# A change to a kernel

A Trainium2 kernel in Tile. Each change is traced through the code before it is run; then its result is given, and at the end why.

## The inputs

From the reference program:

~~~python
D_MODEL = 1024
BATCH = 1
SEQ = 512
DEPTH = 2
N_EVEN = (DEPTH + 1) // 2
N_ODD = DEPTH // 2
EPS = 1e-6
S5_WIDTH = D_MODEL // 2
S5_GROUP = 16
S5_GROUPS = S5_WIDTH // S5_GROUP
S5_STATE = 64
DT_MIN = 1e-3
DT_MAX = 1e-1
SWA_HEADS = 8
SWA_HEAD_DIM = 64
SWA_WIDTH = SWA_HEADS * SWA_HEAD_DIM
DILATED_CONFIGS = ((128, 1), (512, 4), (2048, 16))
SWA_BLOCK = 128
ROPE_THETA = 10000.0
EVEN_IN = S5_WIDTH + 3 * SWA_WIDTH
EVEN_MIX = S5_WIDTH + SWA_WIDTH
MLSTM_HEADS = 8
MLSTM_HEAD_DIM = D_MODEL // MLSTM_HEADS
MLSTM_WIDTH = MLSTM_HEADS * MLSTM_HEAD_DIM
MLSTM_CHUNK = 64
CONV_WIDTH = 4
ODD_IN = 4 * MLSTM_WIDTH + 2 * MLSTM_HEADS
MLP_HIDDEN = 4 * D_MODEL
kernel_name = 'hybrid_s5_dilated_swa_mlstm_trunk'
~~~

The reference program's inputs, by name, type and shape:

~~~text
x: float32 [1, 512, 1024]
norm_mix_g: float32 [2, 1024]
norm_mlp_g: float32 [2, 1024]
mlp_w1: float32 [2, 1024, 4096]
mlp_w2: float32 [2, 4096, 1024]
ev_w_in: float32 [1, 1024, 2048]
s5_a_re: float32 [1, 32, 64]
s5_a_im: float32 [1, 32, 64]
s5_log_dt: float32 [1, 32]
s5_b_re: float32 [1, 32, 64, 16]
s5_b_im: float32 [1, 32, 64, 16]
s5_c_re: float32 [1, 32, 16, 64]
s5_c_im: float32 [1, 32, 16, 64]
s5_d: float32 [1, 512]
s5_w_glu: float32 [1, 512, 512]
swa_q_g: float32 [1, 64]
swa_k_g: float32 [1, 64]
ev_w_out: float32 [1, 1024, 1024]
od_w_in: float32 [1, 1024, 4112]
od_b_gates: float32 [1, 16]
od_conv_w: float32 [1, 4, 2048]
od_conv_b: float32 [1, 2048]
od_head_g: float32 [1, 1024]
od_w_out: float32 [1, 1024, 1024]
~~~

## The kernel

This version passes the check below. Parts that the changes do not touch are left out, as marked.

~~~python
import math
from contextlib import ExitStack
import numpy as np
import concourse.bass as bass
import concourse.tile as tile
from concourse import mybir
from concourse._compat import with_exitstack
F32 = mybir.dt.float32
F32R = mybir.dt.float32r
I32 = mybir.dt.int32
AF = mybir.ActivationFunctionType
ALU = mybir.AluOpType
AX = mybir.AxisListType
P = 128
T = 512
D = 1024
KT = D // P
EPS = 1e-6
NEG = -1e30
MAGIC = 12582912.0
RSQ = float(0x5F3759DF)
ODD_SEQ = ("z0 v0 N0 g0 v1 v2 v3 q0 c0 k0 q1 s0 k1 n0 q2 s1 k2 n1 o0 h0 q3 s2 k3 n2 o1 h1 q4 s3 k4 n3 "
           "v4 v5 v6 v7 o2 h2 q5 s4 k5 n4 o3 h3 q6 s5 k6 n5 o4 h4 q7 s6 k7 n6 o5 h5 o6 s7 h6 n7 o7 h7")
EVEN_SEQ = ("u0 C0 a0 K0 E0 b0 u1 n0 T0 a2 C1 u2 E1 v0 v1 K1 C2 u3 E2 v2 B0 B1 v3 O0 K2 T1 b2 n2 a1 r0 C3 B2 r2 E3 a3 b1 B3 O1 K3 b3 "
            "h0 n3 h1 G0 n1 h2 h3 T2 h4 X h5 h6 h7 T3 G1 r1 h8 h9 h10 h11 h12 r3 O2 h13 h14 h15 h16 h17 h18 O3 h19 h20 h21 h22 h23 h24 h25 h26 h27 h28 "
            "h29 G2 G3 h30 h31 h32 Y h33 h34 ")
OUT_ORDER = (0, 4, 6, 3, 2, 5, 1, 7)
EXTRA = {"PN": list(range(8)), "QADD": [False, True], "SQL": [False, True], "PPOW": [False, True], "TS": [True]}
class Slab:
    def __init__(self, tiles):
        self.tiles = tiles
        self.pos = [0] * len(tiles)
    def mark(self):
        return list(self.pos)
    def reset(self, m):
        self.pos = list(m)
    def get(self, shape, dt=None):
        n = int(np.prod(shape[1:]))
        for i, t in enumerate(self.tiles):
            if self.pos[i] + n <= T:
                ap = t[:, self.pos[i]:self.pos[i] + n]
                self.pos[i] += n
                if dt is not None:
                    ap = ap.bitcast(dt)
                if len(shape) == 3:
                    ap = ap.rearrange("p (a b) -> p a b", b=shape[2])
                return ap
        raise ValueError("slab")
class Trunk:
    def __init__(self, ctx, tc, a, out, dbg=None, stop=None):
        self.ctx, self.tc, self.nc = ctx, tc, tc.nc
        self.a, self.out, self.dbg, self.stop = a, out, dbg or {}, stop
        self.n = 0
        self.cp = ctx.enter_context(tc.tile_pool(name="cp", bufs=1))
        self.wp = ctx.enter_context(tc.tile_pool(name="wp", bufs=3))
        self.tp = ctx.enter_context(tc.tile_pool(name="tp", bufs=2))
        self.ps = ctx.enter_context(tc.tile_pool(name="ps", bufs=2, space=bass.MemoryType.PSUM))
    def t(self, pool, shape, tag, dt=F32, bufs=None):
        self.n += 1
        kw = {} if bufs is None else {"bufs": bufs}
        return pool.tile(list(shape), dt, tag=tag, name=f"{tag}_{self.n}", **kw)
    def c(self, shape, name, dt=F32):
        return self.t(self.cp, shape, name, dt, 1)
    def tmp(self, tag, shape=(P, T), dt=F32, bufs=2):
        return self.t(self.tp, shape, tag, dt, bufs)
    def skip(self, pool, n):
        self.nc.gpsimd.memset(self.t(pool, (P, n // 4), "skip", F32, 1), 0.0)
    def acc(self):
        return self.t(self.ps, (P, T), "acc", F32, 4)
    def psa(self, shape=(P, T)):
        return self.t(self.ps, shape, "psa", F32, 2)
    def psb(self, shape=(P, T)):
        return self.t(self.ps, shape, "psb", F32, 2)
    def tt(self, o, x, y, op):
        return self.nc.vector.tensor_tensor(out=o, in0=x, in1=y, op=op)
    def mul(self, o, x, y):
        return self.tt(o, x, y, ALU.mult)
    def add(self, o, x, y):
        return self.tt(o, x, y, ALU.add)
    def sub(self, o, x, y):
        return self.tt(o, x, y, ALU.subtract)
    def stt(self, o, x, s, y, op0, op1):
        return self.nc.vector.scalar_tensor_tensor(out=o, in0=x, scalar=s, in1=y, op0=op0, op1=op1)
    def ts(self, o, x, s1, op0, s2=None, op1=None):
        if s2 is None:
            return self.nc.vector.tensor_scalar(out=o, in0=x, scalar1=s1, scalar2=None, op0=op0)
        return self.nc.vector.tensor_scalar(out=o, in0=x, scalar1=s1, scalar2=s2, op0=op0, op1=op1)
    def act(self, o, x, f, bias=0.0, scale=1.0, accum=None):
        kw = {} if accum is None else {"accum_out": accum}
        return self.nc.scalar.activation(o, x, f, bias=bias, scale=scale, **kw)
    def copy_act(self, o, x):
        return self.nc.scalar.activation(o, x, AF.Copy)
    def mm(self, o, l, r, start, stop):
        return self.nc.tensor.matmul(o, l, r, start=start, stop=stop)
    def dma(self, o, i):
        return self.nc.sync.dma_start(out=o, in_=i)
    def dump(self, name, ap):
        if name in self.dbg:
            self.nc.sync.dma_start(out=self.dbg[name], in_=ap)
    AHEAD_DMA = 3
    AHEAD_SPLIT = 2
    RAW_BUFS = 3
    MORE_DMA = 1
    def w_init(self, units):
        self.wp2 = None
        self.units, self.wi, self.wd, self.wsx = units, 0, 0, 0
        self.raw, self.split = {}, {}
    def w_dma(self, n):
        while self.wd < n:
            r = self.t(self.wp, (P, 1024), "wr", F32, self.RAW_BUFS)
            u = self.units[self.wd]
            self.dma(r, u() if callable(u) else u)
            self.raw[self.wd] = r
            self.wd += 1
# ... lines 115 to 127 left out
    def w_next(self):
        self.w_pump()
        u = self.split.pop(self.wi)
        self.wi += 1
        self.w_pump()
        return u
    def mm3(self, acc, wh, wl, ah, al, first, last):
        self.mm(acc, wh, ah, first, False)
        self.mm(acc, wh, al, False, False)
        self.mm(acc, wl, ah, False, last)
    def proj(self, acts, acc=None, first=True, last=True, ks=range(KT), order=None):
        acc = acc if acc is not None else self.acc()
        h, l = self.w_next()
        ks = list(ks)
        order = list(order if order is not None else range(len(ks)))
        for n, i in enumerate(order):
            s = slice(i * P, (i + 1) * P)
            ah, al = acts[ks[i]]
            self.mm3(acc, h[:, s], l[:, s], ah, al, first and n == 0, last and n == len(ks) - 1)
        return acc
    def prep(self, k, gi, sq=True):
        g = self.gain[:, gi, k:k + 1]
        x = self.x[k]
        if k == 0:
            self.hgs = self.t(self.hp, (P, 16, T), "hg", F32R, 1)
        hi, lo = self.hgs[:, k], self.hgs[:, 8 + k]
        self.act(hi, x, AF.Identity, scale=g)
        self.stt(lo, x, g, hi.bitcast(F32), ALU.mult, ALU.subtract)
        self.hg[k] = (hi, lo)
        if sq:
            self.sumsq(k, gi)
    def sumsq(self, k, gi):
        x = self.x[k]
        if gi == 0 and self.SSPE:
            sq = self.tmp("ev", bufs=3)
            self.act(sq, x, AF.Square)
            if k == 0:
                self.ssp = self.psb()
            for b in range(4):
                self.mm(self.ssp[:, b:b + 1], sq[:, b * P:(b + 1) * P], self.onec, k == 0 and b == 0, k == KT - 1 and b == 3)
        elif k == 0:
            self.ss = self.tmp("ss", bufs=1)
            self.act(self.ss, x, AF.Square)
        else:
            sq = self.tmp("ev", bufs=3)
            self.act(sq, x, AF.Square)
            self.add(self.ss, self.ss, sq)
    def rsqrt(self, v, pool, tag):
# ... lines 176 to 182 left out
        for _ in range(3):
# ... lines 184 to 187 left out
    def spread(self, col):
        p = self.psb()
        for b in range(4):
            self.mm(p[:, b * P:(b + 1) * P], col[:, b:b + 1].to_broadcast([P, P]), self.ident, True, True)
        r = self.tmp("r", bufs=1)
        self.copy_act(r, p)
        return r
    def norm_cols(self):
        p, self.ssp = getattr(self, 'ssp', None), None
        if p is None:
            p = self.psb()
            for b in range(4):
                self.mm(p[:, b:b + 1], self.ss[:, b * P:(b + 1) * P], self.onec, True, True)
        self.vc = self.tmp("vc", (P, 4), bufs=1)
        self.ts(self.vc, p[:, 0:4], EPS, ALU.add)
    def norm_finish(self):
        self.norm_cols()
        self.rc = self.rsqrt(self.vc, self.tp, "rc")
        self.r = self.spread(self.rc)
    def norm_finish_sq(self):
        self.norm_cols()
        rc2 = self.tmp("rc2", (P, 4), bufs=1)
        self.nc.vector.reciprocal(out=rc2, in_=self.vc)
        return self.spread(rc2)
    def mlp(self, nxt):
        with self.tc.tile_pool(name="mp", bufs=1) as mp:
            for half in range(2):
                s = []
                for m in range(16):
                    z = self.proj(self.hg)
                    if half == 0 and m == 1:
                        r2 = self.norm_finish_sq()
                    rr = self.tmp("rr")
                    self.act(rr, z, AF.Relu)
                    sh = self.t(mp, (P, T), f"sh{m}", F32R)
                    sl = self.t(mp, (P, T), f"sl{m}", F32R)
                    self.act(sh, rr, AF.Square)
                    sf = self.tmp("sf")
                    self.mul(sf, rr, z)
                    self.sub(sl, sf, sh.bitcast(F32))
                    s.append((sh, sl))
                for m in range(KT):
                    o = self.proj(s, first=True, last=False, ks=range(0, 8))
                    self.proj(s, acc=o, first=False, last=True, ks=range(8, 16))
                    e = self.tmp("ev", bufs=3)
                    self.mul(e, o, r2)
                    self.add(self.x[m], self.x[m], e)
                    if half == 1:
                        self.prep(m, nxt)
    TS_AT = (2, 5, 8, 11, 14, 17, 20, 23)
    def t_sums(self, mp, u):
        q = [self.t(mp, (P, 1024), f"tq{n}", bufs=1) for n in range(4)]
        for n in range(4):
            self.dma(q[n], self.a["w2s"][n, u])
        b11, b12, b21, b22 = q
        self.sub(b11, b12, b11)
        self.sub(b12, b22, b12)
        self.sub(b22, b22, b11)
        self.sub(b21, b22, b21)
        for n, r in ((1, b11), (3, b12), (2, b22), (4, b21)):
            d = self.t(self.dp, (P, 1024), f"T{n}_{u}", bufs=1)
            self.dma(d, r)
            self.tq[n, u] = d
    def x_rows(self, i):
        n, t = i // 4, i % 4
        p = self.psb()
        for k in range(4):
            self.nc.tensor.transpose(p[:, k * P:(k + 1) * P], self.x[4 * n + k][:, t * P:(t + 1) * P], self.ident)
        if n == 0:
            r = self.tmp(("ss", "r", "sf", "sf")[t], bufs=(1, 1, 2, 2)[t])
        else:
            r = self.xt(t)
        self.copy_act(r, p)
        self.xr[t, n] = r
    def s_raw(self, i, k):
        first, second = slice(0, 256), slice(256, 512)
        lo, hi = self.sq[k], self.sq[16 + k]
        return {1: lo[:, first], 2: hi[:, first], 3: hi[:, first], 4: hi[:, second],
                5: lo[:, second], 6: hi[:, second], 7: lo[:, first]}[i]
    def prod_unit(self, mp, i, u, accs):
        h, l = self.w_next()
        for k2 in range(2):
            k = 2 * u + k2
            raw = self.s_raw(i, k)
            sp = self.t(mp, (P, 2, 256), "sp", F32R, 5)
            sh, sl = sp[:, 0], sp[:, 1]
            self.copy_act(sh, raw)
            self.sub(sl, raw, sh.bitcast(F32))
            a, b, c, d = self.s_raw(1, k), self.s_raw(5, k), self.s_raw(2, k), self.s_raw(4, k)
            if i == 1:
                self.sub(a, a, b)
                self.add(b, b, d)
            elif i == 4:
                self.sub(d, d, a)
            elif i == 2:
                self.sub(c, c, d)
            s = slice(k2 * T, (k2 + 1) * T)
            for m in range(2):
                ms = slice(m * P, (m + 1) * P)
                self.mm(accs[m], sh[:, ms], h[:, s], k == 0, False)
                self.mm(accs[m], sh[:, ms], l[:, s], False, False)
                self.mm(accs[m], sl[:, ms], h[:, s], False, k == 15)
    def prod_out(self, i, accs):
        def up(t, n, y, c):
            x = self.xr[t, n]
            self.stt(x, y, c[:, t:t + 1], x, ALU.mult, ALU.add)
            if i in self.DONE[t // 2, n]:
                self.dma(self.out[2 * t + n], x)
        for m in range(2):
            y = accs[m]
            if i == 1:
                e = self.pe[m] = self.tmp(("rA", "rB")[m], bufs=1)
                self.copy_act(e, y)
                up(m, 0, y, self.rc2)
            elif i == 4:
                up(2 + m, 0, y, self.nrc2)
            elif i == 6:
                self.add(self.pe[m], self.pe[m], y)
            elif i == 7:
                v = self.pv[m] = self.tmp(("qs", "qv")[m], bufs=1)
                self.add(v, self.pe[m], y)
                up(2 + m, 0, v, self.rc2)
            elif i == 5:
                self.add(self.pv[m], self.pv[m], y)
                self.add(self.pe[m], self.pe[m], y)
                up(2 + m, 1, self.pv[m], self.rc2)
                up(m, 1, self.pe[m], self.rc2)
            else:
                up(m, 0 if i == 2 else 1, y, self.rc2)
    PRODS = (1, 4, 6, 7, 5, 2, 3)
    DONE = {(0, 0): (2,), (0, 1): (3,), (1, 0): (7,), (1, 1): (5,)}
    def mlp_rows(self):
        self.tq, self.xr, self.pe, self.pv = {}, {}, {}, {}
        with self.tc.tile_pool(name="mp", bufs=1) as mp:
            self.sq = []
            p1 = None
            for m in range(32):
                z = self.proj(self.hg)
                if m == 1:
                    self.norm_cols()
                    rc2 = self.tmp("rc2", (P, 8), bufs=1)
                    self.rc2, self.nrc2 = rc2[:, 0:4], rc2[:, 4:8]
                    self.nc.vector.reciprocal(out=self.rc2, in_=self.vc)
                    self.ts(self.nrc2, self.rc2, -1.0, ALU.mult)
                rr = self.tmp("rr")
                self.act(rr, z, AF.Relu)
                s = self.t(mp, (P, T), f"s{m}")
                self.act(s, rr, AF.Square)
                self.sq.append(s)
                if 2 <= m < 10:
                    self.x_rows(m - 2)
                if m in self.TS_AT:
                    self.t_sums(mp, self.TS_AT.index(m))
                if m > 16 and m % 2:
                    p1 = p1 or [self.psa(), self.psa()]
                    self.prod_unit(mp, 1, (m - 17) // 2, p1)
            self.prod_out(1, p1)
            for i in self.PRODS[1:]:
                accs = [self.acc(), self.acc()]
                for u in range(8):
                    self.prod_unit(mp, i, u, accs)
                self.prod_out(i, accs)
    def rows_units(self):
        a = self.a
        un = []
        for m in range(32):
            un.append(a["w1"][1, m])
            if m > 16 and m % 2:
                un.append(a["w2s"][0, (m - 17) // 2])
        src = {4: 4, 6: 2, 7: 3, 5: 1, 2: None, 3: None}
        for i in self.PRODS[1:]:
            q = src[i]
            for u in range(8):
                if i == 2:
                    un.append(a["w2s"][2, u])
                elif i == 3:
                    un.append(a["w2s"][3, u])
                else:
                    un.append(lambda q=q, u=u: self.tq[q, u])
        return un
    def out_proj(self, acts, gi, order=range(KT)):
        for m in range(KT):
            o = self.proj(acts, order=order)
            self.add(self.x[m], self.x[m], o)
            self.prep(m, gi)
    def exp_acc(self, pool, y, z):
        n = list(z.shape)
        mk = pool.mark()
        k, f, i = pool.get(n), pool.get(n), pool.get(n, I32)
        self.ts(k, z, 1.4426950408889634, ALU.mult, MAGIC, ALU.add)
        self.ts(k, k, MAGIC, ALU.subtract, 127.0, ALU.min)
# ... lines 379 to 391 left out
    def sincos(self, pool, sn, cs, th):
        n = list(th.shape)
        mk = pool.mark()
        k, r, r2, ps, pc, q, aa, bb, e = [pool.get(n) for _ in range(9)]
        self.ts(k, th, 0.6366197723675814, ALU.mult, MAGIC, ALU.add)
        self.ts(k, k, MAGIC, ALU.subtract)
        self.stt(r, k, -1.5703125, th, ALU.mult, ALU.add)
        self.stt(r, k, -4.83751296997070312e-4, r, ALU.mult, ALU.add)
        self.stt(r, k, -7.54978994154e-8, r, ALU.mult, ALU.add)
        self.mul(r2, r, r)
        self.ts(ps, r2, -1.9515295891e-4, ALU.mult, 8.3321608736e-3, ALU.add)
        self.mul(ps, ps, r2)
        self.stt(ps, ps, -1.6666654611e-1, r2, ALU.add, ALU.mult)
        self.mul(ps, ps, r)
        self.add(ps, ps, r)
        self.ts(pc, r2, 2.443315711809948e-5, ALU.mult, -1.388731625493765e-3, ALU.add)
        self.mul(pc, pc, r2)
        self.stt(pc, pc, 4.166664568298827e-2, r2, ALU.add, ALU.mult)
        self.stt(pc, pc, -0.5, r2, ALU.add, ALU.mult)
        self.ts(pc, pc, 1.0, ALU.add)
        self.ts(q, k, 0.25, ALU.mult, MAGIC, ALU.add)
# ... lines 413 to 416 left out
        self.ts(bb, aa, 4.0, ALU.is_equal)
        self.sub(e, e, bb)
        self.ts(bb, aa, 1.0, ALU.is_equal)
        self.mul(bb, bb, q)
        self.mul(aa, pc, e)
        self.mul(cs, ps, bb)
        self.sub(cs, aa, cs)
        self.mul(aa, ps, e)
        self.mul(sn, pc, bb)
        self.add(sn, aa, sn)
        pool.reset(mk)
    def s5_params(self, pool):
        G = 32
        u = lambda name, shape=(P, G): self.t(pool, shape, "s5_" + name)
        lp = Slab([self.tmp("rA", bufs=1), self.tmp("rB", bufs=1), self.tmp("qs", bufs=1)])
        prm = self.prm
        are, aim, ldt = prm[:, 0], prm[:, 1], prm[:, 2]
        w = lambda name, shape=(P, G): lp.get(shape)
        dt = w("dt")
        self.exp_acc(lp, dt, ldt)
# ... lines 437 to 532 left out
    def ypair(self, k):
        return self.t(self.zp, (P, 2, T), f"y{k}", F32R)
    def xt(self, k):
        return self.t(self.cp, (P, T), f"x{k}", F32, 1)
    def s5_rot(self, pool, Q):
        nc = self.nc
        gs = slice(8 * Q, 8 * Q + 8)
        v3 = lambda t: t.rearrange("p (g k) -> p g k", k=64)
        A, S = v3(self.xt(6)), v3(self.xt(7))
# ... lines 542 to 557 left out
        E = self.t(pool, (P, 2, 8, 64), "E", bufs=2)
# ... lines 559 to 563 left out
    def powers(self, pool, Q, o, x1, x2, lr, li, cuts):
        gs = slice(8 * Q, 8 * Q + 8)
        for lo, hi in zip(cuts, cuts[1:]):
            n = hi - lo
            v = lambda l: l[:, lo:hi, gs].rearrange("p i g -> p g i").unsqueeze(3).to_broadcast([P, 8, n, 16])
            xv = lambda x: x.unsqueeze(2).to_broadcast([P, 8, n, 16])
            w = self.t(pool, (P, 8, 4, 16), "w1")
            self.mul(o[:, :, lo:hi], xv(x1), v(lr))
            self.mul(w[:, :, 0:n], xv(x2), v(li))
            self.add(o[:, :, lo:hi], o[:, :, lo:hi], w[:, :, 0:n])
    def s5_pow_b(self, pool, Q):
        B = self.t(pool, (P, 4, 8, 16), "bin", bufs=2)
        self.dma(B, self.a["s5_bc"][Q])
        Z = self.t(pool, (P, 8, 8, 16), "Z")
        self.powers(pool, Q, Z, B[:, 0], B[:, 1], self.lrr, self.lsr, (0, 4, 7))
        self.copy_act(Z[:, :, 7], B[:, 0])
        BT = self.t(pool, (P, 8, P), "BT")
# ... lines 581 to 587 left out
    def s5_pow_c(self, pool, Q):
        B = self.s5b[Q]
        dd = self.t(pool, (P, 2, 16), "dd")
        CG = self.t(pool, (P, 8, 9, 16), "CG", bufs=2)
        self.mul(dd, self.s5d[:, Q].unsqueeze(2).to_broadcast([P, 2, 16]), self.eye.unsqueeze(1).to_broadcast([P, 2, 16]))
        self.powers(pool, Q, CG, B[:, 2], B[:, 3], self.la, self.lb, (0, 3, 6, 9))
        self.s5z[Q] = (CG, dd)
    def s5_mats(self, pool, Q):
        CG, dd = self.s5z.pop(Q)
        b1 = self.s5b.pop(Q).rearrange("p n g c -> p (n g c)")
        KS = self.ypair(Q % 2 + 2).bitcast(F32)[:, 0, 0:2 * P]
        KS3 = KS.rearrange("p (h s) -> p h s", s=P)
        DT = self.DT[Q % 2]
# ... lines 601 to 613 left out
    def s5_lift(self, pool, Q):
        U = self.t(pool, (P, 8, 64), "U", bufs=4)
        d = self.t(self.dp, (8, 16, 8, 64), "dl", bufs=4)
        self.dma(d.rearrange("j c g k -> (c g) j k"), self.ul[Q])
        self.dma(U.rearrange("p g k -> p (g k)"), d.rearrange("j c g k -> (j c) (g k)"))
        self.s5u[Q] = U
    def s5_in(self, pool, Q):
        gs = slice(8 * Q, 8 * Q + 8)
        BT = self.s5bt.pop(Q)
# ... lines 623 to 625 left out
        E = self.s5e.pop(Q)
        U = self.s5u[Q]
# ... lines 628 to 632 left out
        w1 = self.t(pool, (P, T), "wi")
        w2 = self.xt(3)
# ... lines 635 to 639 left out
        W = self.t(pool, (P, T), "W", bufs=2)
        self.nc.vector.tensor_tensor_scan(out=W, data0=rho.rearrange("p g k -> p (g k)"), data1=w1, initial=0.0, op0=ALU.mult, op1=ALU.add)
        x1 = self.t(pool, (P, T), "wi")
# ... lines 643 to 647 left out
        X = self.t(pool, (P, 8, 64), "W", bufs=2)
# ... lines 649 to 653 left out
    def s5_out(self, pool, Q):
        CG, DT = self.s5c.pop(Q)
        U, X = self.s5u.pop(Q), self.s5x.pop(Q)
# ... lines 657 to 661 left out
        Y = self.xt(Q)
# ... lines 663 to 669 left out
    def s5_gelu(self, zp, Q):
        yl = self.s5yl.pop(Q)
        self.act(yl, yl, AF.Gelu_apprx_tanh)
        y = self.ypair(Q)
        gh, gl = y[:, 0], y[:, 1]
        self.copy_act(gh, yl)
        self.sub(gl, yl, gh.bitcast(F32))
        self.yg[Q] = (yl, gh, gl)
    def s5_glu(self, zp):
        acts = [(self.yg[k][1], self.yg[k][2]) for k in range(4)]
        accs = []
# ... lines 681 to 688 left out
        for m in range(4):
# ... lines 690 to 698 left out
            self.mix[m] = (yh, yl)
    def qk_unit(self, i, isk, half, tag, bufs):
        z = self.proj(self.hg)
        s = self.tmp(tag, bufs=bufs)
        self.act(s, z, AF.Square)
        c = (self.kp if isk else self.qp)[2 * i + half]
        self.copy_act(c, z)
        return c, s
    def qk_a(self, i, isk):
        self.qk[i, isk] = [self.qk_unit(i, isk, 0, "ev", 3)]
    def qk_b(self, i, isk):
        (A, sa), (B, sb) = self.qk[i, isk][0], self.qk_unit(i, isk, 1, "rr", 2)
        if self.QADD:
            self.add(sa, sa, sb)
        self.qk[i, isk] = [A, B, (sa,) if self.QADD else (sa, sb)]
# ... lines 714 to 729 left out
    def qk_rot(self, i, isk):
        A, B, _, ye = self.qk.pop((i, isk))
# ... lines 732 to 736 left out
        cc = self.tmp("qv", bufs=1)
# ... lines 738 to 752 left out
        for half, r in ((0, rA), (64, rB)):
            dst = self.kp if isk else self.qp
            for hp in range(2):
                self.dma(dst[2 * i + hp][half:half + 64], r[64 * hp:64 * hp + 64])
    def v_unit(self, acts, accs, u):
        h, l = self.w_next()
        for k2 in range(2):
            k = 2 * u + k2
            ah, al = acts[k]
            s = slice(k2 * T, (k2 + 1) * T)
            for b in range(4):
                bs = slice(b * P, (b + 1) * P)
                self.mm(accs[b], ah[:, bs], h[:, s], k == 0, False)
                self.mm(accs[b], ah[:, bs], l[:, s], False, False)
                self.mm(accs[b], al[:, bs], h[:, s], False, k == KT - 1)
    LAG = 2
    PPOW = True
    TS = True
    SQL = False
    QADD = False
    PN = 5
    EVD = [1]
    SSPE = False
    DTQ = "gpsimd"
    def hgt(self, i):
        return self.ats[:, i]
    def att_init(self):
        self.at_steps = [(h, b) for h in range(8) for b in range(4)]
        self.at_p, self.at_qm, self.at_t, self.at_n = {}, {}, {}, 0
        self.ats = self.t(self.hp, (P, 16, T), "hg", F32, 1)
        m = [self.hgt(13), self.hgt(14), self.hgt(15)]
        self.dma(m[0][:, 0:384], self.a["amask"][:, 0:384])
        self.dma(m[1][:, 0:384], self.a["amask"][:, 384:768])
        self.dma(m[2], self.a["amask"][:, 768:1280])
        self.at_mask = [m[0][:, 0:P], m[0][:, P:3 * P], m[1][:, 0:3 * P], m[2]]
# ... lines 788 to 809 left out
    def att_trans(self, h, b):
        at = self.at_t[h] = self.ats[:, 4 * (h % 2):4 * (h % 2) + 4]
        t = self.psb()
        p = self.at_p.pop((h, b))
        for k in range(b + 1):
            self.nc.tensor.transpose(t[:, k * P:(k + 1) * P], p[:, k * P:(k + 1) * P], self.ident)
        dst, src = at[:, 0:b + 1, b * P:(b + 1) * P], t[:, 0:(b + 1) * P].rearrange("p (k q) -> p k q", q=P)
        if b in self.EVD:
            self.nc.vector.tensor_copy(out=dst, in_=src)
        else:
            self.copy_act(dst, src)
    def att_pv(self, h):
# ... lines 822 to 827 left out
        R = self.psb()
# ... lines 829 to 839 left out
    def att_step(self, i):
        if i == 0:
            self.att_init()
        n = len(self.at_steps)
        if i < n:
            self.att_scores(*self.at_steps[i])
        j = i - self.LAG - 1
        if 0 <= j < n and self.at_steps[j][1] == 3 and self.at_steps[j][0] % 2:
            self.att_pv(self.at_steps[j][0])
        if 0 <= i - self.LAG < n:
            self.att_trans(*self.at_steps[i - self.LAG])
    def even(self):
        nc = self.nc
        self.mix, self.qk = {}, {}
        self.s5b, self.s5bt = {}, {}
        self.s5c, self.s5u, self.s5x, self.s5yl, self.s5e, self.s5z, self.yg, self.ul = {}, {}, {}, {}, {}, {}, {}, {}
        with ExitStack() as es:
            zp = self.zp = es.enter_context(self.tc.tile_pool(name="zp", bufs=1))
            qp = es.enter_context(self.tc.tile_pool(name="qkv", bufs=1))
            self.qp = [self.t(qp, (P, T), f"q{h}") for h in range(4)]
            self.kp = [self.t(qp, (P, T), f"k{h}") for h in range(4)]
            s5s = ExitStack()
            sp = s5s.enter_context(self.tc.tile_pool(name="s5", bufs=1))
            self.DT = [self.t(sp, (P, 8, P), f"DT{i}") for i in range(2)]
            for d in self.DT:
                nc.gpsimd.memset(d, 0.0)
            for k in range(KT):
                if k == self.PN:
                    self.s5_params(sp)
                self.prep(k, 0, not self.SQL)
            if self.SQL:
                for k in range(KT):
                    self.sumsq(k, 0)
            def u_proj(m):
                z = self.proj(self.hg)
                if m == 0:
                    self.norm_finish()
                ul = self.xt(4 + m % 2).rearrange("p (j k) -> p j k", j=8)
                self.mul(ul, z.rearrange("p (k j) -> p j k", j=8), self.r.rearrange("p (k j) -> p j k", j=8))
                self.ul[m] = ul
                self.s5_lift(sp, m)
            accs = []
            def v_step(u):
                if u == 0:
                    accs.extend(self.acc() for _ in range(4))
                self.v_unit(self.hg, accs, u)
                if u == 3:
                    self.V = [self.xt(4), self.xt(5), self.t(qp, (P, T), "V2"), self.t(qp, (P, T), "V3")]
                    for b in range(4):
                        self.act(self.V[b], accs[b], AF.Copy, scale=self.rc[:, b:b + 1])
            def s5_done():
                s5s.close()
                self.ap = es.enter_context(self.tc.tile_pool(name="at", bufs=1))
                self.skip(self.ap, 128)
            def glu():
                self.s5_glu(zp)
                self.x_load((0, 1, 2, 3, 6, 7))
            fn = dict(u=u_proj, v=v_step, C=lambda q: self.s5_pow_b(sp, q), K=lambda q: self.s5_pow_c(sp, q), E=lambda q: self.s5_rot(sp, q),
                      T=lambda q: self.s5_mats(sp, q), B=lambda q: self.s5_in(sp, q), O=lambda q: self.s5_out(sp, q),
                      G=lambda q: self.s5_gelu(zp, q), a=lambda n: self.qk_a(n % 2, n // 2), b=lambda n: self.qk_b(n % 2, n // 2),
                      n=lambda n: self.qk_norm(n % 2, n // 2), r=lambda n: self.qk_rot(n % 2, n // 2),
                      h=self.att_step, X=s5_done, Y=glu)
            for step in EVEN_SEQ.split():
                fn[step[0]](*([int(step[1:])] if len(step) > 1 else []))
            self.x_load((4, 5))
            self.out_proj([self.mix[k] for k in range(8)], 1, OUT_ORDER)
    KS4 = 0.25 * (P ** -0.5)
    def gates(self, mp, z):
# ... lines 908 to 929 left out
        last = lambda ap: c4(ap)[:, :, P - 1]
# ... lines 931 to 945 left out
        self.ts(na[R8], A[R8], -1.0, ALU.mult)
        dsc = self.t(self.dp, (8, 2, T), "scr")
        dsd = self.t(self.dp, (8, 4), "scd")
        self.dma(dsc[:, 0], na[R8])
        self.dma(dsc[:, 1], it[R8])
        self.dma(dsd, dc)
        self.scr = dsc
        self.dec = self.t(mp, (P, 8, 4), "dec")
        self.dma(self.dec.rearrange("p h c -> p (h c)"), dsd.rearrange("h c -> (h c)").unsqueeze(0).to_broadcast([P, 32]))
        wr = self.tmp("ev", bufs=3)
        self.sub(c4(wr), c4(pk), bc(al))
        self.act(pk[32:40], wr[R8], AF.Exp)
        fl = self.tmp("ev", bufs=3)
        self.add(fl[R8], b[R8], A[R8])
        self.act(pk[64:72], fl[R8], AF.Exp, scale=-1.0)
        self.pk = pk
    def gate_cols(self, mp):
        nc, pk = self.nc, self.pk
        p = self.psb()
        for c in range(4):
            nc.tensor.transpose(p[:, c * 72:(c + 1) * 72], pk[:, c * P:(c + 1) * P], self.ident[0:72, 0:72])
        self.col = self.t(mp, (P, 4, 72), "col")
        nc.vector.tensor_copy(out=self.col.rearrange("p c k -> p (c k)"), in_=p[:, 0:288])
    def qk_evac(self, mp, z, ti, tag, bufs):
        zb = self.t(mp, (P, T + 4), "zb", bufs=2)
        self.nc.gpsimd.memset(zb[:, 0:4], 0.0)
        self.mul(zb[:, 4:T + 4], z, self.r)
        c = self.tmp("sf")
        self.act(c, zb[:, 4:T + 4], AF.Identity, bias=self.cvb[:, ti:ti + 1], scale=self.cvw[:, ti, 3:4])
        for j in range(3):
            self.stt(c, zb[:, 1 + j:1 + j + T], self.cvw[:, ti, j:j + 1], c, ALU.mult, ALU.add)
        th = self.tmp("rr")
        self.act(th, c, AF.Tanh, scale=0.5)
        o = self.t(mp, (P, T), tag, bufs=bufs)
        self.stt(o, th, 1.0, c, ALU.add, ALU.mult)
        return o
    def odd(self):
        nc = self.nc
        es = ExitStack()
        mp = es.enter_context(self.tc.tile_pool(name="ml", bufs=1))
        ot = es.enter_context(self.tc.tile_pool(name="mo", bufs=1))
# ... lines 987 to 1000 left out
        self.V = None
        accs = []
        def v_part(u):
            if u % 4 == 0:
                accs[:] = [self.acc() for _ in range(4)]
            self.v_unit(self.hg, accs, u % 4)
            if u % 4 == 3:
                self.V = V = self.t(mp, (P, 4, 4, 129), "V", bufs=1)
                nc.gpsimd.memset(V[:, :, :, 128:129], 1.0)
                for b in range(4):
                    self.act(V[:, b, :, 0:P], accs[b].rearrange("p (h e) -> p h e", e=P), AF.Copy, scale=self.rc[:, b:b + 1])
        def z_part(_):
            z = self.proj(self.hg)
            self.gz = self.tmp("ev", bufs=3)
            self.copy_act(self.gz[0:40], z[0:40])
        def q_part(h):
            z = self.proj(self.hg)
            na = self.t(mp, (P, T), "na", bufs=2)
            it = self.t(mp, (P, T), "it", bufs=2)
            self.dma(na, self.scr[h, 0:1].to_broadcast([P, T]))
            self.dma(it, self.scr[h, 1:2].to_broadcast([P, T]))
            st[h] = dict(na=na, it=it, q=self.qk_evac(mp, z, h, "q", 2))
        def k_part(h):
            z = self.proj(self.hg)
            st[h]["k"] = self.qk_evac(mp, z, 8 + h, "k", 2)
        def s_part(h):
# ... lines 1027 to 1029 left out
            S = self.psa()
            for c in range(4):
                cs = slice(c * P, (c + 1) * P)
                self.mm(S[:, cs], k[:, cs], q[:, cs], True, True)
            KTp = self.psb()
            for c in range(3):
                cs = slice(c * P, (c + 1) * P)
                nc.tensor.transpose(KTp[:, cs], k[:, cs], self.ident)
            dx = self.t(mp, (P, T), "dx", bufs=2)
            for c in range(4):
# ... lines 1040 to 1042 left out
            self.stt(dx, S, self.KS4, dx, ALU.mult, ALU.mult)
            KTs = self.t(mp, (P, 3 * P), "KT", bufs=2)
            self.copy_act(KTs, KTp[:, 0:3 * P])
            qi = self.t(mp, (P, T), "qi")
            self.mul(qi[:, P:T], q[:, P:T], s["it"][:, P:T])
            wV = self.t(mp, (P, 3, 129), "wV", bufs=2)
            for c in range(3):
                self.act(wV[:, c], s["V"][:, c, h % 4], AF.Copy, scale=self.col[:, c, 32 + h:33 + h])
            s.update(dx=dx, KT=KTs, qi=qi, wV=wV)
        def n_part(h):
            s = st[h]
            U = self.psb()
            for c in range(3):
                self.mm(U[:, c * 129:(c + 1) * 129], s["KT"][:, c * P:(c + 1) * P], s["wV"][:, c], True, True)
            C = []
            for c in range(3):
                Cc = self.t(mp, (P, 129), "C", bufs=4)
                u = U[:, c * 129:(c + 1) * 129]
                if c == 0:
                    nc.vector.tensor_copy(out=Cc, in_=u)
                else:
                    self.stt(Cc, C[-1], self.dec[:, h, c:c + 1], u, ALU.mult, ALU.add)
                C.append(Cc)
            N = [self.psa(), self.psa()]
            o = lambda c: N[c // 2][:, (c % 2) * 129:(c % 2) * 129 + 129]
            for c in range(4):
                cs = slice(c * P, (c + 1) * P)
                self.mm(o(c), s["dx"][:, cs], s["V"][:, c, h % 4], True, c == 0)
                if c > 0:
                    self.mm(o(c), s["qi"][:, cs], C[c - 1], False, True)
            D = self.t(mp, (P, 4), "D", bufs=2)
            ms = self.t(mp, (P, 4), "ms", bufs=2)
            for n in range(2):
                nc.vector.tensor_copy(out=D[:, 2 * n:2 * n + 2], in_=N[n][:, 0:258].rearrange("p (c k) -> p c k", k=129)[:, :, 128])
            for c in range(4):
                tr = self.t(mp, (P, P), "tr", bufs=2)
                self.act(tr, o(c)[:, 0:P], AF.Square, accum=ms[:, c:c + 1])
            self.stt(D, D, -1.0, D, ALU.mult, ALU.max)
            self.tt(D, D, self.col[:, :, 64 + h], ALU.max)
# ... lines 1082 to 1089 left out
        def o_part(h):
            z = self.proj(self.hg)
            th = self.t(mp, (P, T), "th", bufs=2)
            self.mul(th, z, self.r)
            self.act(th, th, AF.Tanh, scale=0.5)
            st[h]["th"] = th
        def h_part(h):
            s = st[h]
            p = self.psb()
            for c in range(4):
                cs = slice(c * P, (c + 1) * P)
                nc.tensor.transpose(p[:, cs], s["hn"][:, cs], self.ident)
            y = self.tmp("ev", bufs=3)
            self.stt(y, s["th"], 1.0, p, ALU.add, ALU.mult)
            yh = self.t(ot, (P, T), f"mh{h}", F32R)
# ... lines 1105 to 1109 left out
            st.pop(h)
        fn = dict(z=z_part, N=lambda _: self.norm_finish(), g=lambda _: self.gates(mp, self.gz), c=lambda _: self.gate_cols(mp),
                  v=v_part, q=q_part, k=k_part, s=s_part, n=n_part, o=o_part, h=h_part)
        for step in ODD_SEQ.split():
            fn[step[0]](int(step[1:]))
        self.out_proj([mix[k] for k in range(8)], 3)
        es.close()
    def run(self):
        nc = self.nc
        a = self.a
        self.x = [None] * KT
        self.prm = self.c((P, 3, 32), "prm")
        self.dma(self.prm, a["s5_par"])
        self.x_load([0])
        self.gain = self.c((P, 4, KT), "gain")
        self.w_init(self.unit_list())
        self.w_dma(1)
        self.dma(self.gain, a["gain"])
        self.x_load(range(1, 5))
        cst = self.c((P, P + 24), "cst")
        self.dma(cst, a["cst"])
        self.x_load(range(5, 8))
        self.ident, self.onec, self.bones, self.sgn = cst[:, 0:P], cst[:, P:P + 1], cst[:, P + 1:P + 5], cst[:, P + 5:P + 6]
        self.hm, self.eye = cst[:, P + 6:P + 8], cst[:, P + 8:P + 24]
        self.w_dma(2)
        self.s5d = self.c((P, 4, 2), "s5d")
        self.dma(self.s5d, a["s5d"])
        qkg = self.c((P, 4), "qkg")
        self.dma(qkg, a["qkg"])
        rot = self.c((P, 2, T), "rot")
        self.dma(rot, a["rot"])
        self.cos, self.sin = rot[:, 0], rot[:, 1]
        self.ts(qkg[:, 0:2], qkg[:, 0:2], 0.125, ALU.mult)
        self.qkg = qkg
        self.pwh = self.c((P, 4, 4), "pwh")
        nc.gpsimd.memset(self.pwh, -0.5)
        self.dp = self.ctx.enter_context(self.tc.tile_pool(name="dp", bufs=1, space=bass.MemoryType.DRAM))
        self.hp = self.ctx.enter_context(self.tc.tile_pool(name="hp", bufs=1))
        self.hg = [None] * KT
        self.even()
        if self.stop == "l0mix":
            return self.finish()
        self.wp2 = self.ctx.enter_context(self.tc.tile_pool(name="wp2", bufs=1))
        self.mlp(2)
        if self.stop == "l0":
            return self.finish()
        self.odd()
        if self.stop == "l1mix":
            return self.finish()
        self.mlp_rows()
    def unit_list(self):
        a = self.a
        units = []
        for step in EVEN_SEQ.split():
            if step[0] in "uvab":
                n = int(step[1])
                i = {"u": n, "v": 12 + n, "a": 4 + 2 * (n % 2) + 4 * (n // 2), "b": 5 + 2 * (n % 2) + 4 * (n // 2)}[step[0]]
                units.append(a["w_l0"][i])
        units += [a["w_l0"][i] for i in range(16, 26)]
        mlp = lambda l: [a["w1"][l, h * 16 + m] if ph == 0 else a["w2"][h, m] for h in range(2) for ph in range(2) for m in range(16)]
        units += mlp(0)
        base = {"z": 0, "v": 1, "q": 9, "k": 17, "o": 25}
        units += [a["w_l1"][base[step[0]] + int(step[1:])] for step in ODD_SEQ.split() if step[0] in base]
        units += [a["w_l1"][33 + m] for m in range(8)]
        units += self.rows_units()
        return units
    def x_load(self, ks):
        for k in ks:
            self.x[k] = self.xt(k)
            self.dma(self.x[k], self.a["xT"][k])
    def finish(self):
        for k in range(KT):
            self.dma(self.out[k], self.x[k])
def layout(inputs):
    f = np.float32
    i = {k: np.asarray(v) for k, v in inputs.items()}
    a = {}
    cc = np.ascontiguousarray
    a["xT"] = cc(i["x"][0].T.reshape(KT, P, T))
    g = np.stack([i["norm_mix_g"][0], i["norm_mlp_g"][0], i["norm_mix_g"][1], i["norm_mlp_g"][1]])
    a["gain"] = cc(g.reshape(4, KT, P).transpose(2, 0, 1))
    def std(w):
        kt, mt = w.shape[0] // P, w.shape[1] // P
        return w.reshape(kt, P, mt, P).transpose(2, 1, 0, 3).reshape(mt, P, kt * P)
    def mov(w):
        n = w.shape[1] // T
        return w.reshape(4, 2, P, n, T).transpose(3, 0, 2, 1, 4).reshape(4 * n, P, 2 * T)
    perm = np.arange(512).reshape(4, 8, 16).transpose(0, 2, 1).reshape(512)
    w = i["ev_w_in"][0]
    idx = lambda base, t, half: (base + (4 * t + np.arange(4))[:, None] * 64 + 32 * half + np.arange(32)[None]).reshape(-1)
    order = np.concatenate([perm] + [idx(b, t, hf) for b in (512, 1024) for t in range(2) for hf in range(2)])
    ws = [std(w[:, order]), mov(w[:, 1536:2048])]
    glu = i["s5_w_glu"][0][perm][:, perm]
    ws.append(std(glu).reshape(2, 2, P, 512).transpose(0, 2, 1, 3).reshape(2, P, 1024))
    wo = i["ev_w_out"][0]
    ws.append(std(np.concatenate([wo[0:512][perm], wo[512:]], 0)))
    a["w_l0"] = cc(np.concatenate(ws, 0))
    a["w1"] = cc(np.stack([std(i["mlp_w1"][l]) for l in range(2)]))
    a["w2"] = cc(i["mlp_w2"][0].reshape(2, 2, 8, P, 8, P).transpose(0, 4, 1, 3, 2, 5).reshape(2, 16, P, 1024))
    a["w2s"] = cc(i["mlp_w2"][1].reshape(2, 8, 2, P, 2, T).transpose(0, 4, 1, 3, 2, 5).reshape(4, 8, P, 1024))
    w = i["od_w_in"][0]
    gw = np.zeros((D, P), f)
    gw[:, 0:8] = w[:, 4096:4104]
    gw[:, 32:40] = w[:, 4104:4112]
    a["w_l1"] = cc(np.concatenate([std(gw), mov(w[:, 2048:3072]), std(w[:, 0:1024]), std(w[:, 1024:2048]),
                                   std(w[:, 3072:4096]), std(i["od_w_out"][0])], 0))
    a["gb"] = cc(i["od_b_gates"][0].reshape(2, 8).T)
    a["cvw"] = cc(i["od_conv_w"][0].reshape(4, 16, P).transpose(2, 1, 0))
    a["cvb"] = cc(i["od_conv_b"][0].reshape(16, P).T)
    a["hgn"] = cc(i["od_head_g"][0].reshape(8, P).T)
    rst = np.ones((8, T), f)
    rst[:, ::P] = 0.0
    a["rst"] = rst
    a["cmask"] = np.where(np.arange(P)[:, None] <= np.arange(P)[None], f(0), f(NEG)).astype(f)
    two = lambda z: np.concatenate([z, z], 0)
    a["s5_par"] = cc(np.stack([two(i["s5_a_re"][0].T), two(i["s5_a_im"][0].T),
                               np.repeat(i["s5_log_dt"][0][None], P, 0)], 1))
    br, bi = [i[k][0].transpose(1, 0, 2) for k in ("s5_b_re", "s5_b_im")]
    cr, ci = [i[k][0].transpose(2, 0, 1) for k in ("s5_c_re", "s5_c_im")]
    st = lambda x, y: np.concatenate([x, y], 0)
    bcs = np.stack([st(br, bi), st(bi, br), st(cr, ci), st(ci, cr)], 1)
    a["s5_bc"] = cc(bcs.reshape(P, 4, 4, 8, 16).transpose(2, 0, 1, 3, 4))
    s5d = np.zeros((4, 32, 4, 2), f)
    s5d[:, 0:16] = i["s5_d"][0].reshape(4, 2, 4, 16).transpose(2, 3, 0, 1)
    a["s5d"] = s5d.reshape(P, 4, 2)
    qg, kg = i["swa_q_g"][0], i["swa_k_g"][0]
    a["qkg"] = cc(np.stack([np.tile(z, 4) for z in (qg[:32], qg[32:], kg[:32], kg[32:])], 1))
# ... lines 1237 to 1249 left out
    a["rot"] = cc(np.stack([np.tile(np.cos(ang).T, (4, 1)), np.tile(np.sin(ang).T, (4, 1))], 1).astype(f))
# ... lines 1251 to 1261 left out
def trunk_kernel(ctx, tc, a, out, dbg=None, stop=None):
    Trunk(ctx, tc, a, out, dbg, stop).run()
def kernel(**inputs):
    import concourse.bacc as bacc
    from concourse.bass_utils import run_bass_kernel_spmd
    arrays = layout(inputs)
    nc = bacc.Bacc("TRN2", target_bir_lowering=False, num_devices=1)
    aps = {k: nc.dram_tensor("in_" + k, v.shape, mybir.dt.from_np(v.dtype), kind="ExternalInput").ap() for k, v in arrays.items()}
    out = nc.dram_tensor("out_dram", (KT, P, T), F32, kind="ExternalOutput").ap()
    with tile.TileContext(nc, schedule_with_timeline_sim=True) as tc:
        trunk_kernel(tc, aps, out)
    r = run_bass_kernel_spmd(nc, [{"in_" + k: v for k, v in arrays.items()}], core_ids=[0])
    return np.ascontiguousarray(r.results[0]["out_dram"].reshape(4, 2, P, T).transpose(0, 2, 1, 3)).reshape(1, T, D)
~~~

## The check

Each version is built for the chip and then run in the instruction-level simulator with its race detector on. The run must end, and the outputs must be finite and agree with the reference within bounds. A version can fail by a data race, a semaphore race, a deadlock, NaN or inf, wrong values, a read of memory that it has not written, or a refusal by the build. The simulator fills memory that was never written with NaN and refuses most reads of bytes that still belong to an earlier tile. Tile gives a tile its slot at its first write; tiles of one tag take their slots in the order in which the code first writes them, while other ready work may be reordered; a deadlock over slots is found when the kernel is built. The race detector takes semaphore waits and drains, with what follows from them, as order. Queue order serves between TensorE's matmuls and transposes, except in the row-tile case below; on another engine it does not order a compute instruction's write after an earlier compute instruction's read, whatever the distance. It also counts as data races, when nothing orders them, two engines on one PSUM bank and 32-partition quadrant, reads included; two matmuls from different row tiles of one tiling mode into one bank and quadrant; and two Pool instructions in which different Q7 cores both read or both write the same 16 partitions, the cores being counted from each operand's start partition. A wait on an engine's compute instruction covers its earlier compute instructions. Most reads of SBUF or PSUM bytes last written under another tensor's name are refused, padding included.

## Change 1, to the kernel above

~~~diff
--- before.py
+++ after.py
@@ -19,7 +19,7 @@
 NEG = -1e30
 MAGIC = 12582912.0
 RSQ = float(0x5F3759DF)
-ODD_SEQ = ("z0 v0 N0 g0 v1 v2 v3 q0 c0 k0 q1 s0 k1 n0 q2 s1 k2 n1 o0 h0 q3 s2 k3 n2 o1 h1 q4 s3 k4 n3 "
+ODD_SEQ = ("v0 v1 z0 N0 g0 v2 v3 q0 k0 q1 c0 s0 k1 n0 q2 s1 k2 n1 o0 h0 q3 s2 k3 n2 o1 h1 q4 s3 k4 n3 "
            "v4 v5 v6 v7 o2 h2 q5 s4 k5 n4 o3 h3 q6 s5 k6 n5 o4 h4 q7 s6 k7 n6 o5 h5 o6 s7 h6 n7 o7 h7")
 EVEN_SEQ = ("u0 C0 a0 K0 E0 b0 u1 n0 T0 a2 C1 u2 E1 v0 v1 K1 C2 u3 E2 v2 B0 B1 v3 O0 K2 T1 b2 n2 a1 r0 C3 B2 r2 E3 a3 b1 B3 O1 K3 b3 "
             "h0 n3 h1 G0 n1 h2 h3 T2 h4 X h5 h6 h7 T3 G1 r1 h8 h9 h10 h11 h12 r3 O2 h13 h14 h15 h16 h17 h18 O3 h19 h20 h21 h22 h23 h24 h25 h26 h27 h28 "
@@ -209,45 +209,20 @@
         rc2 = self.tmp("rc2", (P, 4), bufs=1)
         self.nc.vector.reciprocal(out=rc2, in_=self.vc)
         return self.spread(rc2)
-    def mlp(self, nxt):
-        with self.tc.tile_pool(name="mp", bufs=1) as mp:
-            for half in range(2):
-                s = []
-                for m in range(16):
-                    z = self.proj(self.hg)
-                    if half == 0 and m == 1:
-                        r2 = self.norm_finish_sq()
-                    rr = self.tmp("rr")
-                    self.act(rr, z, AF.Relu)
-                    sh = self.t(mp, (P, T), f"sh{m}", F32R)
-                    sl = self.t(mp, (P, T), f"sl{m}", F32R)
-                    self.act(sh, rr, AF.Square)
-                    sf = self.tmp("sf")
-                    self.mul(sf, rr, z)
-                    self.sub(sl, sf, sh.bitcast(F32))
-                    s.append((sh, sl))
-                for m in range(KT):
-                    o = self.proj(s, first=True, last=False, ks=range(0, 8))
-                    self.proj(s, acc=o, first=False, last=True, ks=range(8, 16))
-                    e = self.tmp("ev", bufs=3)
-                    self.mul(e, o, r2)
-                    self.add(self.x[m], self.x[m], e)
-                    if half == 1:
-                        self.prep(m, nxt)
     TS_AT = (2, 5, 8, 11, 14, 17, 20, 23)
-    def t_sums(self, mp, u):
+    def t_sums(self, mp, l, u):
         q = [self.t(mp, (P, 1024), f"tq{n}", bufs=1) for n in range(4)]
         for n in range(4):
-            self.dma(q[n], self.a["w2s"][n, u])
+            self.dma(q[n], self.a["w2s"][l, n, u])
         b11, b12, b21, b22 = q
         self.sub(b11, b12, b11)
         self.sub(b12, b22, b12)
         self.sub(b22, b22, b11)
         self.sub(b21, b22, b21)
         for n, r in ((1, b11), (3, b12), (2, b22), (4, b21)):
-            d = self.t(self.dp, (P, 1024), f"T{n}_{u}", bufs=1)
+            d = self.t(self.dp, (P, 1024), f"T{l}_{n}_{u}", bufs=1)
             self.dma(d, r)
-            self.tq[n, u] = d
+            self.tq[l, n, u] = d
     def x_rows(self, i):
         n, t = i // 4, i % 4
         p = self.psb()
@@ -259,6 +234,24 @@
             r = self.xt(t)
         self.copy_act(r, p)
         self.xr[t, n] = r
+    def x_cols(self, k):
+        n = k // 4
+        p = self.psb() if k % 2 == 0 else self.psa()
+        for t in range(4):
+            self.nc.tensor.transpose(p[:, t * P:(t + 1) * P], self.xr[t, n][:, (k % 4) * P:(k % 4 + 1) * P], self.ident)
+        return p
+    def x_back(self, n):
+        p = {}
+        for k in range(4 * n, 4 * n + 4):
+            p[k] = self.x_cols(k)
+            if n == 0:
+                self.x[k] = self.xt(4 + k)
+                self.copy_act(self.x[k], p[k])
+        for k in range(4 * n, 4 * n + 4):
+            if n == 1:
+                self.x[k] = self.xt(k - 4)
+                self.copy_act(self.x[k], p[k])
+            self.prep(k, 2)
     def s_raw(self, i, k):
         first, second = slice(0, 256), slice(256, 512)
         lo, hi = self.sq[k], self.sq[16 + k]
@@ -287,11 +280,11 @@
                 self.mm(accs[m], sh[:, ms], h[:, s], k == 0, False)
                 self.mm(accs[m], sh[:, ms], l[:, s], False, False)
                 self.mm(accs[m], sl[:, ms], h[:, s], False, k == 15)
-    def prod_out(self, i, accs):
+    def prod_out(self, i, accs, last):
         def up(t, n, y, c):
             x = self.xr[t, n]
             self.stt(x, y, c[:, t:t + 1], x, ALU.mult, ALU.add)
-            if i in self.DONE[t // 2, n]:
+            if last and i in self.DONE[t // 2, n]:
                 self.dma(self.out[2 * t + n], x)
         for m in range(2):
             y = accs[m]
@@ -316,8 +309,8 @@
                 up(m, 0 if i == 2 else 1, y, self.rc2)
     PRODS = (1, 4, 6, 7, 5, 2, 3)
     DONE = {(0, 0): (2,), (0, 1): (3,), (1, 0): (7,), (1, 1): (5,)}
-    def mlp_rows(self):
-        self.tq, self.xr, self.pe, self.pv = {}, {}, {}, {}
+    def mlp(self, l):
+        self.xr, self.pe, self.pv = {}, {}, {}
         with self.tc.tile_pool(name="mp", bufs=1) as mp:
             self.sq = []
             p1 = None
@@ -337,33 +330,35 @@
                 if 2 <= m < 10:
                     self.x_rows(m - 2)
                 if m in self.TS_AT:
-                    self.t_sums(mp, self.TS_AT.index(m))
+                    self.t_sums(mp, l, self.TS_AT.index(m))
                 if m > 16 and m % 2:
                     p1 = p1 or [self.psa(), self.psa()]
                     self.prod_unit(mp, 1, (m - 17) // 2, p1)
-            self.prod_out(1, p1)
+            self.prod_out(1, p1, l)
             for i in self.PRODS[1:]:
                 accs = [self.acc(), self.acc()]
                 for u in range(8):
                     self.prod_unit(mp, i, u, accs)
-                self.prod_out(i, accs)
-    def rows_units(self):
+                self.prod_out(i, accs, l)
+                if l == 0 and i in (2, 3):
+                    self.x_back(i - 2)
+    def mlp_units(self, l):
         a = self.a
         un = []
         for m in range(32):
-            un.append(a["w1"][1, m])
+            un.append(a["w1"][l, m])
             if m > 16 and m % 2:
-                un.append(a["w2s"][0, (m - 17) // 2])
+                un.append(a["w2s"][l, 0, (m - 17) // 2])
         src = {4: 4, 6: 2, 7: 3, 5: 1, 2: None, 3: None}
         for i in self.PRODS[1:]:
             q = src[i]
             for u in range(8):
                 if i == 2:
-                    un.append(a["w2s"][2, u])
+                    un.append(a["w2s"][l, 2, u])
                 elif i == 3:
-                    un.append(a["w2s"][3, u])
+                    un.append(a["w2s"][l, 3, u])
                 else:
-                    un.append(lambda q=q, u=u: self.tq[q, u])
+                    un.append(lambda q=q, u=u: self.tq[l, q, u])
         return un
     def out_proj(self, acts, gi, order=range(KT)):
         for m in range(KT):
@@ -1010,7 +1005,7 @@
                 for b in range(4):
                     self.act(V[:, b, :, 0:P], accs[b].rearrange("p (h e) -> p h e", e=P), AF.Copy, scale=self.rc[:, b:b + 1])
         def z_part(_):
-            z = self.proj(self.hg)
+            z = self.proj(self.hg, acc=self.psa())
             self.gz = self.tmp("ev", bufs=3)
             self.copy_act(self.gz[0:40], z[0:40])
         def q_part(h):
@@ -1146,17 +1141,18 @@
         self.dp = self.ctx.enter_context(self.tc.tile_pool(name="dp", bufs=1, space=bass.MemoryType.DRAM))
         self.hp = self.ctx.enter_context(self.tc.tile_pool(name="hp", bufs=1))
         self.hg = [None] * KT
+        self.tq = {}
         self.even()
         if self.stop == "l0mix":
             return self.finish()
         self.wp2 = self.ctx.enter_context(self.tc.tile_pool(name="wp2", bufs=1))
-        self.mlp(2)
+        self.mlp(0)
         if self.stop == "l0":
             return self.finish()
         self.odd()
         if self.stop == "l1mix":
             return self.finish()
-        self.mlp_rows()
+        self.mlp(1)
     def unit_list(self):
         a = self.a
         units = []
@@ -1166,12 +1162,11 @@
                 i = {"u": n, "v": 12 + n, "a": 4 + 2 * (n % 2) + 4 * (n // 2), "b": 5 + 2 * (n % 2) + 4 * (n // 2)}[step[0]]
                 units.append(a["w_l0"][i])
         units += [a["w_l0"][i] for i in range(16, 26)]
-        mlp = lambda l: [a["w1"][l, h * 16 + m] if ph == 0 else a["w2"][h, m] for h in range(2) for ph in range(2) for m in range(16)]
-        units += mlp(0)
+        units += self.mlp_units(0)
         base = {"z": 0, "v": 1, "q": 9, "k": 17, "o": 25}
         units += [a["w_l1"][base[step[0]] + int(step[1:])] for step in ODD_SEQ.split() if step[0] in base]
         units += [a["w_l1"][33 + m] for m in range(8)]
-        units += self.rows_units()
+        units += self.mlp_units(1)
         return units
     def x_load(self, ks):
         for k in ks:
@@ -1205,8 +1200,7 @@
     ws.append(std(np.concatenate([wo[0:512][perm], wo[512:]], 0)))
     a["w_l0"] = cc(np.concatenate(ws, 0))
     a["w1"] = cc(np.stack([std(i["mlp_w1"][l]) for l in range(2)]))
-    a["w2"] = cc(i["mlp_w2"][0].reshape(2, 2, 8, P, 8, P).transpose(0, 4, 1, 3, 2, 5).reshape(2, 16, P, 1024))
-    a["w2s"] = cc(i["mlp_w2"][1].reshape(2, 8, 2, P, 2, T).transpose(0, 4, 1, 3, 2, 5).reshape(4, 8, P, 1024))
+    a["w2s"] = cc(i["mlp_w2"].reshape(2, 2, 8, 2, P, 2, T).transpose(0, 1, 5, 2, 4, 3, 6).reshape(2, 4, 8, P, 1024))
     w = i["od_w_in"][0]
     gw = np.zeros((D, P), f)
     gw[:, 0:8] = w[:, 4096:4104]
~~~

### Trace

1. The diff, in order.
 - `ODD_SEQ`: `v0 v1` now precede `z0 N0 g0`, and `c0` moves after `q1`. Touches weight units and the PSUM tags acc, psa and psb.
 - The old `mlp(nxt)` is removed, with its `sh`/`sl` tiles and `norm_finish_sq` call.
 - `t_sums` gains `l`: DRAM tags `T{l}_{n}_{u}`, dictionary key `tq[l, n, u]`.
 - New `x_cols`/`x_back`: transposes of `xr` into psb/psa, copies to new tiles of tags x0..x7, then `prep(k, 2)`.
 - `prod_out` gains `last`, which gates the output DMA.
 - `mlp(l)` replaces `mlp_rows` and runs for both layers; `mlp_units(l)` feeds it.
 - `z_part` accumulates in a psa bank.
 - `self.tq = {}` moves to `run`; `w2s` gains a layer axis; `w2` goes.

2. Layout of `w2s`. The reshape axes are (layer 2, row half 2, u 8, k2 2, P, column half 2, T). The transpose `(0, 1, 5, 2, 4, 3, 6)` gives layer, row half, column half, u, P, k2, T, reshaped to (2, 4, 8, P, 1024). Without the layer axis this equals the old `transpose(0, 4, 1, 3, 2, 5)`. `self.a["w2s"][l, n, u]` is therefore a [128, 1024] block. `w2` has no reader left once the old `mlp` and the old units are gone. Closed.

3. Unit order against consumption. `mlp_units` emits w1 for m = 0..31, with a `w2s[l, 0, (m-17)//2]` after each odd m from 17: 17→0, 31→7. `mlp` calls `proj` and then `prod_unit(mp, 1, ...)` at the same m. Six products of 8 units follow in `PRODS` order. The lambdas bind only q and u as defaults and take `l` from each call's own scope, so no late binding crosses layers. `tq` is filled by m = 23, at least 16 units before product 4 needs it. `unit_list` runs before `self.tq = {}`, but the lambdas are evaluated later. Fine; the pump's exact lookahead lies in omitted `w_pump`.

4. The odd sequence. `v0` takes four acc banks, held until `v3`; `z0` therefore cannot take a fifth, and `self.proj(self.hg, acc=self.psa())` uses psa instead. `N0` runs before `v3`, where `self.rc` scales V. `g0` sets `self.scr` before `q0` reads it, and `self.pk` before `c0`; `c0` precedes `s0`, which uses `self.col`. The units follow the same string. `gates` is partly omitted; nothing printed conflicts.

5. Layer 0, going to rows. At entry `x[k]` is a tile of tag xk, from `x_load`. For i = 0..3, `x_rows` transposes columns t of x[0..3] into psb and copies to tags ss, r, sf, sf. `norm_cols` at m = 1 has read the old ss first. For i = 4..7 it reads x[4..7] (tags x4..x7) and writes `self.xt(t)`, tags x0..x3. The old tiles in x0..x3 had their last reads at i = 3, so each copy waits only on earlier work. Closed for l = 0.

6. Back to columns, n = 0. `DONE` puts the last updates of n = 0 rows at products 2 and 7; product 2 comes later, and `x_back(0)` runs after it. Question: does `prep(0, 2)` take tag ss while `xr[0, 0]` still sits there? All four `x_cols` calls come in the first loop, before any `prep`, so the old ss tile's last reader is earlier. The new `x[k] = self.xt(4 + k)` takes x4..x7, whose old tiles ended in `x_rows(7)`. No cycle. Result: x[0..3] live in x4..x7.

7. Back to columns, n = 1, after product 3. Four transposed banks are held together: k = 4, 6 in psb and k = 5, 7 in psa, two each, which both tags have. Then `self.xt(k - 4)` takes x0..x3, whose `xr[t, 1]` tiles are fully read by those transposes. `prep(k, 2)` needs no PSUM, since gi is not 0. Result: x[4..7] live in x0..x3. The two halves have exchanged their tags.

8. What happens to that exchange before layer 1? `out_proj` in `odd` does `self.add(self.x[m], self.x[m], o)` in place, and `prep(m, 3)` only reads x. No printed line of `odd` or `out_proj` reassigns `self.x`. So `mlp(1)` enters with x[0..3] in x4..x7 and x[4..7] in x0..x3.

9. Layer 1, `x_rows`. i = 0..3 reads x[0..3] and writes ss, r, sf, sf: no slot conflict. At i = 4: n = 1, t = 0. Transposes read x[4..7] columns 0..127 into psb tile A; then `r = self.xt(t)` is a new tile of tag x0, bufs 1, written by `self.copy_act(r, p)`. Its slot is held by x[4]. Question: are x[4]'s reads over? No: i = 5, 6 and 7 each read `self.x[4 + k]` with k = 0 again, columns 128.., 256.., 384... The slot is released only after all of x[4]'s readers, so copy 4 waits for the transposes of i = 7.

10. Can those transposes run ahead of copy 4? Each needs a psb tile, and `psb` has bufs 2. i = 5 takes tile B; its copy to x1 waits likewise on x[5], which is read until i = 7. i = 6 needs a third psb slot: A is freed only after copy 4, B only after copy 5. Copy 4 waits on i = 6 and i = 7 for x0's slot; i = 6 waits on copy 4 or 5 for a psb bank. The cycle is closed, and reordering ready work does not open it. The pattern would survive by holding four PSUM banks at once, which `x_back` does and `x_rows`, with two psb banks, does not.

11. Remaining: SBUF. Layer 0's mp pool now has the shape that layer 1's already had (32 s tiles, four tq, five sp), beside the same surrounding pools, so no new peak arises there. `prod_out` with `last = 0` skips output DMAs, so only layer 1 writes `out`. Operands are fp32 transposes into PSUM and ScalarE copies out, legal per the Trainium skill's PSUM page, which allows ScalarE reads of PSUM.

12. Weighing. Numerics, unit order and layer 0's conversions hold. The tag exchange of steps 6 and 7 makes layer 1's `x_rows(4)` demand the slot of a tile still to be read, with two psb banks for four pending transposes. This holds on every schedule and would be met while the kernel is built, ahead of any run. The forecast is a deadlock over slots.

Verdict before the run: it deadlocks (chance of passing: 4 in 100).

### Result

The version deadlocked.

~~~text
DeadlockException: Deadlock detected!
Tile x0_1710_8105 (needed by I-8106, InstActivation from kernel.py::92) is waiting for a slot of tag 'x0' of pool 'cp' (bufs=1); all of that tag's slots are held by x0_1144_5442.
Tile x1_1718_8147 (needed by I-8148, InstActivation from kernel.py::92) is waiting for a slot of tag 'x1' of pool 'cp' (bufs=1); all of that tag's slots are held by x1_1146_5449.
Tile psb_1725_8184 (needed by I-8185, InstMatmult from kernel.py::230) is waiting for a slot of tag 'psb' of pool 'ps' (bufs=2); all of that tag's slots are held by psb_1709_8100, psb_1717_8142.
If the tiles on a line above must be live at the same time, raise bufs= for their tag or give some of them another tag.
  line 1265, in kernel: with tile.TileContext(nc, schedule_with_timeline_sim=True) as tc:
~~~

## Trying a fix

Steps 9 and 10 found it, after step 7's exchange: x0_1710 and x1_1718 are the row tiles of i = 4 and 5, x0_1144 and x1_1146 are x[4] and x[5], and psb_1725 is i = 6's bank. Layer 1's row tiles need tags x4 to x7.

~~~diff
--- before.py
+++ after.py
@@ -224,5 +224,5 @@
             self.dma(d, r)
             self.tq[l, n, u] = d
-    def x_rows(self, i):
+    def x_rows(self, l, i):
         n, t = i // 4, i % 4
         p = self.psb()
@@ -232,5 +232,5 @@
             r = self.tmp(("ss", "r", "sf", "sf")[t], bufs=(1, 1, 2, 2)[t])
         else:
-            r = self.xt(t)
+            r = self.xt(4 * l + t)
         self.copy_act(r, p)
         self.xr[t, n] = r
@@ -329,5 +329,5 @@
                 self.sq.append(s)
                 if 2 <= m < 10:
-                    self.x_rows(m - 2)
+                    self.x_rows(l, m - 2)
                 if m in self.TS_AT:
                     self.t_sums(mp, l, self.TS_AT.index(m))
~~~

Layer 1 now puts xr[t, 1] into x4 to x7, whose x[0..3] tiles are last read at i = 3, so each copy waits only on earlier transposes and frees its psb bank. Layer 0 keeps x0 to x3. No tile or byte is added. What remains is the risk the deadlock hid: a race the run alone shows, or layer 0's new product sums missing the bounds. Both look small. Chance of passing: 87 in 100.

The patched version passed the check.

The run confirms that the patch cures the deadlock: the version builds and passes, though it was not run on a chip. It adds no ordering, no tile and no bank, and gives up no part of the change. The three edits are one repair and were run together. The cause's "Layer 1's row tiles need tags x4 to x7" is too wide: those of n = 0 keep ss, r and sf.

## Why change 1 failed

A tag's slot comes free only after its tile's last access, read or write. The code's `bufs` counts give the number of slots, and the message shows the wait for a slot.

What protected `x_rows` before the change was that x[4..7] sat in x4..x7 there, so the tiles of x0..x3 had had their last reads at i = 3. The old `mlp` added into `self.x[m]` in place and renamed nothing.

On a chip. The build stops while the instructions are being ordered, so no program exists and nothing reaches a chip.

The trace in hindsight. The forecast of a deadlock over slots was right. Steps 7 to 10 decided it, and they hold: the exchanged tags, their survival through the printed lines of `odd`, and the cycle over single-buffer x tags and two psb banks.

Step 3's "at least 16 units before product 4 needs it" holds for the blocks filled at m = 23, which are those of u = 7. After m = 23 come 8 w1 units, 4 w2s units and seven product-4 units, so the unit that takes u = 7 is the 20th. Product 4's first unit is only the 13th, but it needs u = 0, filled at m = 2.

The pass of the patched version settles the unit order, `w2s` layout and odd reordering as far as the simulator goes.

To carry over. When a one-layer routine that renames buffers is made to run for several layers, trace which tag holds each tile on entry to the second run. For every single-buffer tag that it requests, check that the remaining reads of the tile in that slot need no slot, in PSUM or elsewhere, that only the waiting work can free.
